# A change to a kernel

A Trainium2 kernel in Tile. Each change is traced through the code before it is run; then its result is given, and at the end why.

## The inputs

From the reference program:

~~~python
D_MODEL = 1024
BATCH = 1
SEQ = 1024
DEPTH = 1
CTX_LEN = 256
GRID_W = 64
N_HEADS = 16
N_KV_HEADS = 4
GROUP = N_HEADS // N_KV_HEADS
HEAD_DIM = D_MODEL // N_HEADS
ATTN_WIDTH = N_HEADS * HEAD_DIM
KV_WIDTH = N_KV_HEADS * HEAD_DIM
WINDOW = 128
Q_BLOCK = 128
ROPE_BASE = 10000.0
CONV_WIDTH = D_MODEL
CONV_SIZE = 3
N_EXPERTS = 16
EXPERT_FF = D_MODEL
CAPACITY_FACTOR = 2
N_MOD = 6
IN_WIDTH = ATTN_WIDTH + 2 * KV_WIDTH + 3 * CONV_WIDTH + 2 * D_MODEL
EPS = 1e-6
NEG_INF = -1e30
kernel_name = "hybrid_gated_swa_shortconv_ecmoe_dit"
_drawn_inputs = setup_inputs
def setup_inputs(seed: int = 0) -> dict:
    key = jax.random.key(seed)
    ks = jax.random.split(key, 20)
    f32 = jnp.float32
    def nrm(k, shape, scale):
        return jax.random.normal(k, shape, f32) * scale
    return {
        'x': nrm(ks[0], (BATCH, SEQ, D_MODEL), 1.0),
        'c': nrm(ks[1], (BATCH, D_MODEL), 1.0),
        'ctx': nrm(ks[2], (BATCH, CTX_LEN, D_MODEL), 1.0),
        'c_ctx': nrm(ks[3], (D_MODEL,), 1.0),
        'w_mod': nrm(ks[4], (DEPTH, D_MODEL, N_MOD * D_MODEL), 0.5 * D_MODEL ** -0.5),
        'b_mod': nrm(ks[5], (DEPTH, N_MOD * D_MODEL), 0.02),
        'norm1_g': 1.0 + nrm(ks[6], (DEPTH, D_MODEL), 0.02),
        'w_in': nrm(ks[7], (DEPTH, D_MODEL, IN_WIDTH), D_MODEL ** -0.5),
        'attn_sink': nrm(ks[8], (DEPTH, N_KV_HEADS, GROUP), 0.5),
        'conv_w': nrm(ks[9], (DEPTH, CONV_SIZE, CONV_WIDTH), CONV_SIZE ** -0.5),
        'w_proj_attn': nrm(ks[10], (DEPTH, ATTN_WIDTH, D_MODEL), ATTN_WIDTH ** -0.5),
        'w_proj_conv': nrm(ks[11], (DEPTH, CONV_WIDTH, D_MODEL), CONV_WIDTH ** -0.5),
        'w_out': nrm(ks[12], (DEPTH, D_MODEL, D_MODEL), D_MODEL ** -0.5),
        'norm2_g': 1.0 + nrm(ks[13], (DEPTH, D_MODEL), 0.02),
        'w_router': nrm(ks[14], (DEPTH, D_MODEL, N_EXPERTS), D_MODEL ** -0.5),
        'w_exp_gate': nrm(ks[15], (DEPTH, N_EXPERTS, D_MODEL, EXPERT_FF), D_MODEL ** -0.5),
        'w_exp_up': nrm(ks[16], (DEPTH, N_EXPERTS, D_MODEL, EXPERT_FF), D_MODEL ** -0.5),
        'w_exp_down': nrm(ks[17], (DEPTH, N_EXPERTS, EXPERT_FF, D_MODEL), EXPERT_FF ** -0.5),
        'final_norm_g': 1.0 + nrm(ks[18], (D_MODEL,), 0.02),
    }
def setup_inputs(seed=0):
    import zlib
    import numpy as np
    out = dict(_drawn_inputs(seed))
    spreads = {}
    factors = {'ctx': 15.206,
     'b_mod': 2.909,
     'norm1_g': 6.835,
     'attn_sink': 8.0,
     'norm2_g': 43.393,
     'final_norm_g': 8.52,
     'c_ctx': 4.507}
    for name, (base, spread) in spreads.items():
        noise = np.random.default_rng([zlib.crc32(name.encode()), seed]).standard_normal(out[name].shape)
        drawn = base * np.exp(spread * noise) if base else spread * noise
        out[name] = jnp.asarray(drawn.astype(out[name].dtype))
    for name, factor in factors.items():
        out[name] = (out[name] * factor).astype(out[name].dtype)
    return out
~~~

## The kernel

This version passes the check below. Parts that the changes do not touch are left out, as marked.

~~~python
from contextlib import ExitStack, nullcontext
import concourse.bass as bass
import concourse.tile as tile
from concourse import mybir
from concourse._compat import with_exitstack
from concourse.masks import make_identity
F32 = mybir.dt.float32
FR = mybir.dt.float32r
BF = mybir.dt.bfloat16
I32 = mybir.dt.int32
AF = mybir.ActivationFunctionType
OP = mybir.AluOpType
PSUM = bass.MemoryType.PSUM
DRAM = bass.MemoryType.DRAM
T, D, L = 1024, 1024, 256
NT, NK = T // 128, D // 128
# ... lines 17 to 22 left out
def hybrid_layer(ctx, tc, x, c, cx, c_ctx, w_mod, b_mod, norm1_g, w_in, attn_sink, conv_w,
# ... lines 24 to 37 left out
    consts = ctx.enter_context(tc.tile_pool(name="consts", bufs=1))
# ... lines 39 to 73 left out
    stage_cm = tc.tile_pool(name="stage", bufs=1)
    stage = stage_cm.__enter__()
# ... lines 76 to 80 left out
    X = {}
# ... lines 82 to 111 left out
    rows = stage.tile([48, 128], F32, name="gs", bufs=2)
# ... lines 113 to 135 left out
    sf = stage.tile([128, 2, NK], F32, name="sf")
# ... lines 137 to 143 left out
    mA = stage.tile([128, NK, 2], F32, name="mA")
    mS = stage.tile([128, NK, 2], F32, name="mS")
    cols = stage.tile([128, 48], F32, name="cols")
    bsc1 = stage.tile([128, NK], F32, name="bsc1")
    sink = stage.tile([128, H], F32, name="sink")
    nsink = stage.tile([128, H], F32, name="nsink")
    ones = consts.tile([128, 1], F32, name="ones")
    onehot = consts.tile([128, 4], F32, name="onehot")
    jsh = mc.tile([128, 10], I32, name="jsh")
    ksh = mc.tile([128, 8], F32, name="ksh")
    def small_tables():
# ... lines 155 to 163 left out
        for i in range(3):
            nc.vector.tensor_scalar(onehot[:, i:i + 1], ones, float(i == 1), None, op0=OP.mult)
# ... lines 166 to 170 left out
    def raw_tile():
        return stage.tile([128, 1024], F32, name="raw", bufs=3)
    def split(src_ap, shape):
        raw = raw_tile()
        hi = stage.tile([128, 1024], FR, name="whi", bufs=2)
        lo = stage.tile([128, 1024], FR, name="wlo", bufs=2)
        nc.sync.dma_start(out=raw.rearrange("p (a b) -> p a b", a=shape), in_=src_ap)
        nc.scalar.copy(out=hi, in_=raw)
# ... lines 179 to 184 left out
    ss = stage.tile([128, 10], F32, name="ss")
    rr = stage.tile([128, 10], F32, name="rr")
# ... lines 187 to 200 left out
    def mod_split(n, h):
        odd = n % 2
        wh = (xcp if odd else qk).tile([128, 4, 256], FR, name=("t1", "xt")[odd], bufs=2)
        wl = stage.tile([128, 4, 256], FR, name="wlo", bufs=2) if odd else qk.tile([128, 4, 256], FR, name=("kh", "kl")[h])
        raw = wms[n][:, h * 4:h * 4 + 4]
        nc.scalar.copy(out=wh, in_=raw)
# ... lines 207 to 250 left out
    def modulate_part(pt, k, hf):
        if k % 4 == 0:
            for hl in range(2):
                X[hl, k // 4, hf] = hxp.tile([128, 4, 512], FR, name=f"x{hl}{k // 4}{hf}")
        modulate(pt, k, X[0, k // 4, hf][:, k % 4], X[1, k // 4, hf][:, k % 4], 0)
# ... lines 256 to 262 left out
    def gate_half(blk, half, st):
        if half == 1 and blk + 1 < 2 * NK:
            gate_load(blk + 1)
        wh, wl = st[blk]
        pf = psB() if "alone" in st and half == 1 else psF()
        ts = slice(half * 512, half * 512 + 512)
        for k in range(NK):
            mm3(wh[:, k], wl[:, k], [(pf, X[0, k // 4, half][:, k % 4], X[1, k // 4, half][:, k % 4])],
# ... lines 271 to 273 left out
        gs = stage.tile([128, 512], F32, name="gs", bufs=2)
        nc.scalar.copy(out=gs, in_=pf)
# ... lines 276 to 284 left out
    def wpart_load(c0, k2):
        raw = raw_tile() if k2 < 3 else stage.tile([128, 1024], F32, name="whi", bufs=2)
# ... lines 287 to 291 left out
    def wgroup_split(k2, raw):
        w = qk.tile([128, 2, 2, 512], FR, name=f"wq{k2}")
        nc.scalar.copy(out=w[:, 0], in_=raw)
# ... lines 295 to 335 left out
    def kv_post(pa, ci, t0):
# ... lines 337 to 340 left out
        nc.scalar.copy(out=v2[:, :, :, 0], in_=pv)
# ... lines 342 to 345 left out
        if ci:
            kr = qk.tile([128, 2, 8, HD], F32, name="t1", bufs=2)[:, :, 0:G]
            nc.scalar.copy(out=kr, in_=pk)
# ... lines 349 to 352 left out
        for t in range(2):
            krb = kr[:, t, :, None, :].to_broadcast([128, G, 2, HD])
            nc.scalar.copy(out=kh[:, t], in_=krb)
            nc.vector.tensor_tensor(out=kl[:, t], in0=krb, in1=kh[:, t].bitcast(F32), op=OP.subtract)
        for t in range(2):
            for hl, kx in ((0, kh), (1, kl)):
# ... lines 359 to 362 left out
                eng = nc.vector.tensor_copy if hl else nc.scalar.copy
# ... lines 364 to 366 left out
    def q_post(pa, qg, t0):
        qr = rope_pair(pa.rearrange("p t (h d) -> p t h d", h=8), 8, t0)
        q2 = qk.tile([128, 2, 8, 2, HD], FR, name="q2")
        nc.scalar.copy(out=q2[:, :, :, 0], in_=qr)
        nc.vector.tensor_tensor(out=q2[:, :, :, 1], in0=qr, in1=q2[:, :, :, 0].bitcast(F32), op=OP.subtract)
        for t in range(2):
            for gg in range(2):
# ... lines 374 to 378 left out
                eng = nc.vector.tensor_copy if gg else nc.scalar.copy
                eng(out=qs, in_=pt.bitcast(F32))
                nc.scalar.dma_start(out=qd[qg * 2 + gg, t0 + t], in_=qs.bitcast(F32))
    def mod_row(n, w_tile, acc_tile, more=False):
        def load(k):
            row, k = n + 2 + k // NK, k % NK
            w = w_tile()
            nc.gpsimd.dma_start(out=w, in_=w_mod[k * 128:(k + 1) * 128, row * 1024:row * 1024 + 1024])
# ... lines 387 to 391 left out
        for k in range(NK):
            w = rws.pop(0)
            nc.gpsimd.tensor_scalar(w, w, sf[:, 0, k:k + 1], 1.0, op0=OP.mult, op1=OP.mult)
            if k:
                if k == 1:
                    acc = acc_tile()
                nc.gpsimd.tensor_tensor(out=acc, in0=w, in1=first if k == 1 else acc, op=OP.add)
            else:
                first = w
            if k == NK - 1:
                nc.gpsimd.dma_start(out=rowp[n], in_=acc)
# ... lines 403 to 408 left out
    acc = [acc_pair(psA()), acc_pair(psA())]
    def step(k, pairs):
        for a in pairs:
            for t in range(2):
                nat_part(acc[a][:, t], wg, hx(0), hx(1), 2 * a + t, k)
    with tc.manual_schedule(engines={mybir.EngineType.PE, mybir.EngineType.DVE, mybir.EngineType.Activation}):
# ... lines 415 to 470 left out
        acc.append(acc_pair(one_tile()))
# ... lines 472 to 479 left out
    kv_post(acc[0], 0, 0)
# ... lines 481 to 486 left out
    lates = [lambda: kv_post(acc[1], 0, 2), lambda: kv_post(acc[2], 0, 4)]
# ... lines 488 to 521 left out
    class Unit:
# ... lines 523 to 569 left out
        def turn(self, ci):
# ... lines 571 to 575 left out
            nc.scalar.copy(out=th, in_=pt)
            nc.vector.tensor_tensor(out=tl, in0=pt, in1=th.bitcast(F32), op=OP.subtract)
            self.th[ci] = (th, tl)
        def values(self, ci):
# ... lines 580 to 585 left out
            if ci == last:
                g, i, po = self.g, self.i, self.po
                ot = at.tile([64, 512], F32, name="ot", bufs=3)
                nc.scalar.copy(out=ot, in_=po[64:128])
# ... lines 590 to 592 left out
    def x_sums(ks):
# ... lines 594 to 611 left out
        for n in range(2):
            hi = stage.tile([128, 2, 512], FR, name="whi", bufs=2)
            lo = stage.tile([128, 2, 512], FR, name="wlo", bufs=2)
            rv = r[n].rearrange("p (a b) -> p a b", a=2)
            nc.scalar.copy(out=hi, in_=rv)
# ... lines 617 to 623 left out
    def parts_of(src, hi, lo):
        nc.scalar.copy(out=hi, in_=src)
        nc.vector.tensor_tensor(out=lo, in0=src, in1=hi.bitcast(F32), op=OP.subtract)
# ... lines 627 to 636 left out
    def pool_work():
        for n in range(1, 4):
            yield from mod_row(n, w_tile, lambda: osp.tile([128, 1024], F32, name="acc"), n < 3)
# ... lines 640 to 643 left out
    def o_sums(ks):
        o1, o2 = osp.tile([128, 2, 512], F32, name="acc"), osp.tile([128, 2, 512], F32, name="w", bufs=2)
# ... lines 646 to 649 left out
        hi, lo = (stage.tile([128, 2, 512], FR, name=nm, bufs=2) for nm in ("whi", "wlo"))
        parts_of(o1, hi, lo)
# ... lines 652 to 695 left out
    def mp_slot(i):
        return mp.tile([128, 1024], F32, name=f"mp{i}")
# ... lines 698 to 710 left out
    def spread_row(dst, src):
        nc.sync.dma_start(out=dst[0:1], in_=src)
        for hf in range(2):
            hs = slice(hf * 512, hf * 512 + 512)
            pt = psT()
            nc.tensor.matmul(pt, lhsT=ones[0:1].to_broadcast([1, 128]), rhs=dst[0:1, hs], start=True, stop=True)
            nc.scalar.copy(out=dst[:, hs], in_=pt)
# ... lines 718 to 734 left out
    def split2(src, hi, lo):
        nc.scalar.copy(out=hi, in_=src)
        tt(out=lo, in0=src, in1=hi.bitcast(F32), op=OP.subtract)
        return hi, lo
    def split_big(src):
        return split2(src, *[stage.tile([128, 8, 128], FR, name=nm, bufs=2) for nm in ("whi", "wlo")])
    class Pair:
# ... lines 742 to 771 left out
        def quad(self, q):
            b = self.b
            i, hs, p, u = ((0, h1, b[0], self.u2), (1, h0, b[1], self.u2), (1, h1, self.p57, self.u2), (0, h0, b[3], None))[q]
            if self.kind == 0:
                if q == 0:
                    st["cs"] = [mp_slot(0), mp_slot(1)]
                o_ = st["cs"][i][:, hs]
                if u is None:
                    nc.scalar.copy(out=o_, in_=p)
# ... lines 781 to 783 left out
            if self.kind < 3:
                o_ = st["cs" if self.kind == 1 else "y"][i][:, hs]
# ... lines 786 to 797 left out
        def conv(self, i, part):
            if part == 0:
                if i == 0:
                    st["y"] = [mp_slot(2), mp_slot(3)]
                self.cw = [cols[:, 24 + s * 8 + self.m + 4 * i:25 + s * 8 + self.m + 4 * i] for s in range(3)]
            z, o_, cw = st["cs"][i], st["y"][i], self.cw
            if part == 0:
                nc.scalar.activation(out=o_, in_=z, func=AF.Copy, scale=cw[1])
                nc.vector.scalar_tensor_tensor(out=o_[:, 1:], in0=z[:, :-1], scalar=cw[0], in1=o_[:, 1:], op0=OP.mult, op1=OP.add)
            else:
                nc.vector.scalar_tensor_tensor(out=o_[:, :-1], in0=z[:, 1:], scalar=cw[2], in1=o_[:, :-1], op0=OP.mult, op1=OP.add)
        def signal_load(self, q):
            i, hs = ((0, h1), (1, h0), (1, h1), (0, h0))[q]
            if self.n < NP - 1 or q < 2:
                g = stage.tile([128, 512], F32, name="gs", bufs=2)
            else:
                if q == 2:
                    self.g = stage.tile([128, 2, 512], F32, name="wlo", bufs=2)
                g = self.g[:, q % 2]
            nc.sync.dma_start(out=g, in_=gd[1, self.m + 4 * i, :, hs])
            self.sig[q] = g
        def signal(self, q):
            nc.scalar.activation(out=self.sig[q], in_=self.sig[q], func=AF.Sigmoid)
    def two(t):
        return t.rearrange("p (a b) -> p a b", a=2)
    def o_load(ks):
        st["o"] = ks, [two(mp_slot(7)), two(mp_slot(5))]
        o_rows(nc.sync, ks, *st["o"][1])
    def o_split():
        o_ = st["o"][1][0]
        st["op"] = two(mp_slot(6)).bitcast(FR), o_.bitcast(FR)
        parts_of(o_, *st["op"])
    def o_out():
        sums_out(0, st["o"][0], 0, *st["op"])
        sums_out(0, st["o"][0], 1, st["o"][1][1])
    def y_out(m):
        for i in range(2):
            nc.sync.dma_start(out=yd[m + 4 * i], in_=st["y"][i])
    def y_split():
        y = two(st["y"][0])
        st["yp"] = two(mp_slot(6)).bitcast(FR), y.bitcast(FR)
        parts_of(y, *st["yp"])
    def y_sums_out(m):
        sums_out(1, m, 0, *st["yp"])
        sums_out(1, m, 1, two(st["y"][1]))
    takes = (("t1", (tx, "t1")), ("t3", (tx, "t3")), ("b11", (0, 0)), ("b22", (1, 1)), ("t4", (tx, "t4")), ("t2", (tx, "t2")), ("b21", (1, 0)))
    opsets = [{nm: X[nm] for nm in ("t1", "t2", "t3", "t4")}, {}, {}]
    for kh, th in ((0, 0), (1, 0), (1, 1)):
        opsets[0][f"b{kh + 1}{th + 1}"] = [X[hl, kh, th] for hl in range(2)]
    def op_load(which, j):
        nm, at_ = takes[j]
        if nm[0] == "t":
            hi, lo = (tx.tile([128, 4, 512], FR, name=f"{nm}{hl}") for hl in range(2))
            n = ("t1", "t3", "t4", "t2").index(nm)
            src = [sums[which][n, hl] for hl in range(2 if n < 2 else 1)]
        else:
            kh, th = at_
            hi, lo = (hxp.tile([128, 4, 512], FR, name=f"x{hl}{kh}{th}") for hl in range(2))
            ts = slice(th * 512, th * 512 + 512)
            if which:
                src = [yd[kh * 4:kh * 4 + 4, :, ts].rearrange("k p f -> p k f")]
            else:
                src = [od[kh * 512:kh * 512 + 512, ts].rearrange("(k p) f -> p k f", p=128)]
        for v, d in zip((hi, lo) if len(src) == 2 else (lo,), src):
            nc.sync.dma_start(out=v.bitcast(F32), in_=d)
        opsets[which + 1][nm] = [hi, lo]
    def op_split(which, j):
        hi, lo = opsets[which + 1][takes[j][0]]
        for ks in (slice(0, 2), slice(2, 4)):
            nc.scalar.copy(out=hi[:, ks], in_=lo[:, ks].bitcast(F32))
            tt(out=lo[:, ks], in0=lo[:, ks].bitcast(F32), in1=hi[:, ks].bitcast(F32), op=OP.subtract)
    st, prev = {}, None
    mps = [None] * NK
    turn = {}
    def at_turn(n, slot, f):
        turn.setdefault(n * 7 + slot, []).append(f)
    for which, n in ((0, 12), (1, 16)):
        for j in range(7):
            at_turn(n - 1, j + 1, lambda which=which, j=j: op_load(which, j))
            if j > 1:
                at_turn(n - 1, j + (5 if (which, j) == (0, 2) else 4), lambda which=which, j=j: op_split(which, j))
    for m in range(4):
        n = 3 * m + 3
        at_turn(n, 2, lambda m=m: y_out(m))
# ... lines 882 to 887 stand in the diff
        nc.sync.dma_start(out=acc, in_=rowp[n])
        nc.sync.dma_start(out=br, in_=b_mod[:, (n + 2) * 1024:(n + 3) * 1024].rearrange("o (h f) -> (o h) f", h=2))
# ... lines 890 to 900 stand in the diff
    def row_out():
# ... lines 902 to 910 stand in the diff
        at_turn(0, b + 4, o_split)
        at_turn(0, b + 5, o_out)
    def gate_rows(p):
        for i in range(2):
            m = p + 4 * i
            mps[m] = mp_slot((0, 4, 2, 6)[p] + i)
            nc.sync.dma_start(out=mps[m], in_=gd[0, m])
    def gate_sigmoid(p):
        for i in range(2):
            nc.scalar.activation(out=mps[p + 4 * i], in_=mps[p + 4 * i], func=AF.Sigmoid)
    for p in range(4):
        at_turn(12 + p, 1, lambda p=p: gate_rows(p))
        at_turn(12 + p, 5, lambda p=p: gate_sigmoid(p))
    rtc = stage.tile([128, 2, NK], F32, name="rtc")
    wr = stage.tile([128, NK, E], F32, name="wr")
    wrg = stage.tile([128, NK, 2, E], FR, name="wrg")
    bb = stage.tile([128, E], F32, name="bb")
    def router_load():
        nc.sync.dma_start(out=wr, in_=w_router.rearrange("(k p) e -> p k e", p=128))
        nc.sync.dma_start(out=rtc, in_=rowd[1:3].rearrange("j (k p) -> p j k", p=128))
    at_turn(13, 2, router_load)
    wo_raw = {}
    def wo_load(j, t):
        k = KO[j]
        nc.sync.dma_start(out=t, in_=w_out[k * 128:(k + 1) * 128])
        wo_raw[j] = t
    woh, wol = [None] * NK, [None] * NK
    def out_weight(j):
        k = KO[j]
        both = hxp.tile([128, 2, 1024], FR, name=("x000", "x100", "x011", "x111", "x101", "x001", "x010", "x110")[j])
        woh[k], wol[k] = both[:, 0], both[:, 1]
        nc.scalar.copy(out=woh[k], in_=wo_raw[j])
        tt(out=wol[k], in0=wo_raw[j], in1=woh[k].bitcast(F32), op=OP.subtract)
    def wo_whi(j):
        wo_load(j, stage.tile([128, 1024], F32, name="whi", bufs=2))
    def early_signals():
        cur.signal_load(2)
        cur.signal_load(3)
    at_turn(NP - 1, 1, lambda: wo_load(3, raw_tile()))
    at_turn(NP - 1, 2, lambda: wo_whi(2))
    for j, nxt_ in enumerate((4, 6, None, 7)):
        at_turn(NP - 1, 3 + j, lambda j=j: out_weight(j))
        if nxt_:
            at_turn(NP - 1, 3 + j, lambda j=nxt_: wo_load(j, raw_tile()))
        else:
            at_turn(NP - 1, 3 + j, lambda: wo_whi(5))
            at_turn(NP - 1, 3 + j, early_signals)
    at_turn(NP - 1, 6, lambda: out_weight(4))
    KO = (0, 4, 1, 5, 2, 6, 3, 7)
    in_order = tc.manual_schedule(engines={mybir.EngineType.PE, mybir.EngineType.DVE, mybir.EngineType.Activation,
                                           mybir.EngineType.Pool, mybir.EngineType.SP})
    in_order.__enter__()
    cur = Pair(0)
    cur.sums13()
    cur.split22()
    for n in range(NP):
        cur.banks()
        nxt = None
        last = n == NP - 1
        for slot in range(7):
            cur.product(slot)
            if slot == 0:
                cur.split11()
                if last:
                    for j in range(2):
                        wo_load(j, raw_tile())
                if n == 0:
                    cur.sums24()
                if not last:
                    nxt = Pair(n + 1)
                cur.s5 = tmp()
                nc.scalar.copy(out=cur.s5, in_=cur.b[0])
                if prev:
                    prev.quad(0)
                    prev.quad(1)
                    if prev.kind == 4:
                        prev.signal_load(2)
                        prev.signal_load(3)
            elif slot == 1:
                if prev and prev.kind < 4:
# ... lines 991 to 994 left out
            elif slot == 2:
                cur.s1 = tmp()
                nc.scalar.copy(out=cur.s1, in_=cur.b[3])
# ... lines 998 to 1036 left out
    def merged_hi(m, qs):
        for q in qs:
            nc.scalar.copy(out=mh[q][m // 4][:, m % 4], in_=mps[m][:, q * 256:(q + 1) * 256])
# ... lines 1040 to 1065 left out
    rp_cm = tc.tile_pool(name="rp", bufs=1, side="right")
    rp = rp_cm.__enter__()
    g1r = stage.tile([128, 1024], F32, name="wlo", bufs=2)
    bcast_row(g1r, rowd[0:1])
    sh2r = stage.tile([128, 1024], F32, name="whi", bufs=2)
    g2nr = stage.tile([128, 1024], F32, name="whi", bufs=2)
    bcast_row(sh2r, rowd[1:2])
    bcast_row(g2nr, rowd[2:3])
    ss2 = rp.tile([128, NT], F32, name="ss2")
    r2 = rp.tile([128, NT], F32, name="r2")
    aux = rp.tile([128, NT, E, 5], BF, name="aux")
    t128 = rp.tile([128, NT], BF, name="t128")
    slot = rp.tile([128, 128], BF, name="slot")
# ... lines 1079 to 1104 left out
    def square(t, x1t, pa, cs, acc):
        nc.scalar.activation(out=pa[:, cs], in_=x1t[:, cs], func=AF.Square, accum_out=acc)
# ... lines 1107 to 1115 left out
    def turn_x1(x1t, k0, kn):
# ... lines 1117 to 1119 left out
        eng = nc.scalar.copy if k0 % 8 == 0 else nc.vector.tensor_copy
        xT = stage.tile([128, 4, 128], F32, name="gs", bufs=2)
        eng(out=xT[:, 0:kn], in_=pt.rearrange("p (a b) -> p a b", a=kn))
        return [xT[:, j] for j in range(kn)]
    def turn_split(x1t):
        lo = stage.tile([128, NK, 128], FR, name="wlo", bufs=2)
        xT = []
        for kk in (slice(0, 4), slice(4, 8)):
# ... lines 1128 to 1132 left out
            hi = stage.tile([128, 4, 128], FR, name="gs", bufs=2)
            nc.scalar.copy(out=hi, in_=ptv)
# ... lines 1135 to 1137 left out
    def logits(xT):
# ... lines 1139 to 1142 left out
        lT = stage.tile([2 * E, 128], F32, name="lT")
        nc.scalar.copy(out=lT, in_=pl)
# ... lines 1145 to 1165 left out
    def repeat(t):
# ... lines 1167 to 1170 left out
        nc.scalar.copy(out=tru[:, ts], in_=pair[:, ts].bitcast(BF).rearrange("p (n a) -> p n a", a=2)[:, :, 1])
    def router_row():
# ... lines 1173 to 1175 left out
        bc = stage.tile([E, 1], F32, name="bc")
        nc.vector.tensor_copy(out=bc, in_=pl[0:E, 0:1])
        nc.vector.tensor_tensor(out=wr, in0=wr, in1=rtc[:, 1, :, None].to_broadcast([128, NK, E]), op=OP.mult)
        nc.scalar.copy(out=wrg[:, :, 0], in_=wr)
# ... lines 1180 to 1185 left out
    def tables():
        rc = stage.tile([128, 152], F32, name="gs", bufs=2)
# ... lines 1188 to 1192 left out
        rt0 = stage.tile([128, 2, 128], F32, name="gs", bufs=2)
# ... lines 1194 to 1317 left out
        mo.tile(shape, FR, name=nm)
# ... lines 1319 to 1338 left out
    def wunit():
# ... lines 1340 to 1345 left out
        nc.scalar.copy(out=hi, in_=raw)
# ... lines 1347 to 1393 left out
    posm = rp.tile([128, NT, E], BF, name="posm")
# ... lines 1395 to 1424 left out
    idxs = rp.tile([128, E], I32, name="idxs")
    gates = rp.tile([128, E], F32, name="gates")
# ... lines 1427 to 1453 left out
    def transpose_split(src, n):
        h_ = mo.tile([128, NK, 128], FR, name=n + "h", bufs=1)
        l_ = mo.tile([128, NK, 128], FR, name=n + "l", bufs=1)
        for kk in range(2):
# ... lines 1458 to 1463 left out
            nc.scalar.copy(out=h_[:, ks], in_=ptv)
# ... lines 1465 to 1527 left out
    for e in range(E):
# ... lines 1529 to 1542 left out
        if e == E - 2:
            identb = mo.tile([128, 128], BF, name="part", bufs=8)
            nc.scalar.copy(out=identb, in_=ident)
# ... lines 1546 to 1556 left out
    for t in range(NT):
        x2.append(mp_slot(t))
        nc.sync.dma_start(out=x2[t], in_=md[t * 128:(t + 1) * 128])
    yt = [mo.tile([128, 1024], FR, name="part", bufs=8) for _ in range(2)]
    for s in range(2):
        hs = slice(s * 512, s * 512 + 512)
        nc.scalar.copy(out=yt[0][:, hs], in_=ye[:, hs])
# ... lines 1564 to 1597 left out
def _tables():
    import numpy as np
    row = np.repeat(np.arange(T // 64, dtype=np.float32), 64)
    col = np.tile(np.arange(64, dtype=np.float32), T // 64)
    inv = (np.float32(10000.0) ** (-np.arange(16, dtype=np.float32) / np.float32(16))).astype(np.float32)
    ar, ac = row[:, None] * inv[None], col[:, None] * inv[None]
# ... lines 1604 to 1647 left out
~~~

## The check

Each version is built for the chip and then run in the instruction-level simulator with its race detector on. The run must end, and the outputs must be finite and agree with the reference within bounds. A version can fail by a data race, a semaphore race, a deadlock, NaN or inf, wrong values, a read of memory that it has not written, or a refusal by the build. The simulator fills memory that was never written with NaN and refuses most reads of bytes that still belong to an earlier tile. Tile gives a tile its slot at its first write; tiles of one tag take their slots in the order in which the code first writes them, while other ready work may be reordered; a deadlock over slots is found when the kernel is built.

## Change 1, to the kernel above

~~~diff
--- before.py
+++ after.py
@@ -882,6 +882,8 @@
         at_turn(n, 5, lambda: sums_of(nc.vector, *map(two, st["y"])))
         at_turn(n + 1, 0, y_split)
         at_turn(n + 1, 1, lambda m=m: y_sums_out(m))
+    onehotr = stage.tile([128, 4], FR, name="onehotr")
+    nc.scalar.copy(out=onehotr, in_=onehot)
     def row_load(n):
         acc = mp_slot(4)
         br, nr = (stage.tile([128, 512], F32, name="gs", bufs=2)[0:2] for i in range(2))
@@ -890,11 +892,17 @@
         if n == 2:
             nc.sync.dma_start(out=nr, in_=norm2_g.rearrange("o (h f) -> (o h) f", h=2))
         st["row"] = n, acc, br, nr
+    def row_split():
+        n, acc, br, nr = st["row"]
+        st["rp"] = mp_slot(7).bitcast(FR), acc.bitcast(FR)
+        parts_of(acc, *st["rp"])
     def row_total():
         n, acc, br, nr = st["row"]
         pf = psT()[0:2]
         for hf in range(2):
-            nc.tensor.matmul(pf, lhsT=onehot[:, 1 - hf:3 - hf], rhs=acc[:, hf * 512:hf * 512 + 512], start=(hf == 0), stop=(hf == 1))
+            for p in range(2):
+                nc.tensor.matmul(pf, lhsT=onehotr[:, 1 - hf:3 - hf], rhs=st["rp"][p][:, hf * 512:hf * 512 + 512],
+                                 start=(hf + p == 0), stop=(hf + p == 2))
         tt(out=br, in0=pf, in1=br, op=OP.add)
         if n == 2:
             nc.vector.scalar_tensor_tensor(out=br, in0=br, scalar=1.0, in1=nr, op0=OP.add, op1=OP.mult)
@@ -902,9 +910,10 @@
         n, acc, br, nr = st["row"]
         nc.sync.dma_start(out=rowd[n].rearrange("(h f) -> h f", h=2), in_=br)
     for n in range(4):
-        at_turn(2 * n, 6, lambda n=n: row_load(n))
-        at_turn(2 * n + 2, 2, row_total)
-        at_turn(2 * n + 2, 5, row_out)
+        at_turn(2 * n + 2, 6, lambda n=n: row_load(n))
+        at_turn(2 * n + 3, 6, row_split)
+        at_turn(2 * n + 4, 2, row_total)
+        at_turn(2 * n + 4, 5, row_out)
     for ks, b in ((2, 0), (3, 10)):
         at_turn(0, b, lambda ks=ks: o_load(ks))
         at_turn(0, b + 3, lambda: sums_of(nc.vector, *st["o"][1]))
~~~

### Trace

1. The hunks, in order.
 - Hunk 1 adds tile `onehotr`, `[128, 4]` FR in pool `stage` (own tag, bufs=1), and a ScalarE copy of the whole of `onehot` into it.
 - Hunk 2 adds `row_split`: `mp_slot(7)` viewed as FR takes the high part, and `acc` (`mp_slot(4)`) viewed as FR takes the low part.
 - Hunk 2 also turns two fp32 matmuls into `pf = psT()[0:2]` into four FR matmuls.
 - Hunk 3 moves `row_load` from turn 2n slot 6 to turn 2n+2 slot 6, adds `row_split` at turn 2n+3 slot 6, and moves `row_total` and `row_out` to turn 2n+4, slots 2 and 5.

2. The copy `nc.scalar.copy(out=onehotr, in_=onehot)`. Its input is the full tile, declared `onehot = consts.tile([128, 4], F32, name="onehot")`: columns 0, 1, 2, 3, or 16 bytes per partition. The printed writer, inside `small_tables`, is `for i in range(3): nc.vector.tensor_scalar(onehot[:, i:i + 1], ones, float(i == 1), ...)`.
 - i=0 writes column 0 with 0.0.
 - i=1 writes column 1 with 1.0.
 - i=2 writes column 2 with 0.0, and the loop ends.
 Does column 3 get a value? This loop does not give it one. Before the change the only printed reader was `lhsT=onehot[:, 1 - hf:3 - hf]`: hf=0 takes columns 1:3 and hf=1 takes columns 0:2. The passing version therefore never needed column 3 there. Lines 155 to 163 and 166 to 170 of that part are left out; no printed line fills column 3. On the printed lines, the copy reads 4 bytes in each of 128 partitions that nothing has written. `consts` has bufs=1 and the tag is the tile's own, so no earlier tile of that tag supplies them.

3. Does it matter that column 3 of `onehotr` is never used afterwards? The new matmuls take `onehotr[:, 1 - hf:3 - hf]`, again columns 1:3 and 0:2, so column 3 never enters a product. The output values would not carry the NaN. The check nevertheless names a read of memory that was not written as a failure by itself, and the copy is an executed ScalarE instruction whose access pattern names column 3. The unused destination does not remove the read.

4. Accumulation flags in `row_total`. The (hf, p) order is (0,0), (0,1), (1,0), (1,1), with hf+p = 0, 1, 1, 2. `start` is true only on the first and `stop` only on the last. This is one group in one `pf`, as the Trainium skill's PSUM page asks: the first matmul clears the written bits and the rest add. For hf=0 the stationary columns are (1, 0), so row 0 of `pf` gets the partition sum selected by column 1. Column 1 is all ones, so this is the sum over 128 partitions of the first 512 columns. For hf=1 the columns are (0, 1), and row 1 gets the second half. The values are hi + lo, so the sum equals the old fp32 one closely; 1.0 and 0.0 survive the FR conversion exactly. Sound.

5. Operands of `row_split`. `parts_of(src, hi, lo)` runs a ScalarE copy of `acc` into `mp_slot(7)`, then a VectorE subtract `out=lo, in0=src, in1=hi.bitcast(F32)` with `lo` being the same bytes as `src`. Both operands advance element for element at the same address, and `o_split` has the same form. The Trainium skill warns of in-place hazards for partly overlapping single-source operations; this is a two-source subtract at exact overlap. Both matmul inputs are then FR, written by engines as FR. All operands are in SBUF, and `pf` spans 2 partitions by 512 fp32, one bank. Legal.

6. Does `mp_slot(7)` clash? Keys are turn*7+slot. `o_load` takes mp7 and mp5 at keys 0 and 10, and `o_out` ends at keys 5 and 15. The rows run as follows.
 - n=0: load 20, split 27, total 30, out 33.
 - n=1: load 34, split 41, total 44, out 47.
 - n=3: load 62, split 69, total 72, out 75.
 `gate_rows` takes mp4 at key 13*7+1 = 92 and mp6/mp7 at key 106. `y_split` uses mp6 only. Each mp7 and mp4 lifetime ends before the next first write in code order, so no slot cycle arises from these tags.

7. The `gs` tag (bufs=2) holds `br` from load to `row_out`, and for n=2 also `nr` from load to `row_total`. The last release moves from key 61 to key 75, turn 10. The `signal_load` users of `gs` belong to kind 4 by the printed `prev.kind == 4`; the exact turn of their first loads lies in left-out lines. The gate rows at turns 12 to 15 precede them in the printed schedule, so the two spans look apart.

8. Consumers of `rowd`. `router_load` reads `rowd[1:3]` at key 93; `row_out` for n=1 and n=2 is at keys 47 and 61. `rowd[0:1]` is read after the loop. `rowp[n]` is read later than before, so its Pool producer gains time. That part of the change keeps order.

9. Placement of the copy: it stands before `in_order`, as `small_tables` is a function called in left-out lines; the ScalarE copy depends on the VectorE writes through the tile, and Tile orders them. The order cannot supply a value for column 3.

10. Weighing. The schedule move, the split and the four matmuls hold. The one fault is in hunk 1: a four-column read of a tile whose printed writer fills three. It does not depend on schedule and comes before the pair loop begins. The forecast is a refusal at that copy for reading bytes never written; the remaining doubt is a fill of column 3 in an unseen line.

Verdict before the run: it reads memory that it has not written, or goes out of bounds (chance of passing: 9 in 100).

### Result

The version read memory that it had not written, or went out of bounds.

~~~text
RuntimeError: Attempt to read data for sbuf tensor onehot_171 (id: 25) accessed memory that's partially uninitialized
~~~

## Trying a fix

Steps 2 and 3 found this fault: the message's `onehot_171` is the `onehot` tile, whose unwritten column 3 the whole-tile copy into `onehotr` reads. The repair confines the copy to columns 0:3, all that the matmul slices 1:3 and 0:2 need.

~~~diff
--- before.py
+++ after.py
@@ -884,5 +884,5 @@
         at_turn(n + 1, 1, lambda m=m: y_sums_out(m))
     onehotr = stage.tile([128, 4], FR, name="onehotr")
-    nc.scalar.copy(out=onehotr, in_=onehot)
+    nc.scalar.copy(out=onehotr[:, 0:3], in_=onehot[:, 0:3])
     def row_load(n):
         acc = mp_slot(4)
~~~

The copy now reads exactly the three columns that the loop writes, and both stationary slices lie inside them. Space and schedule are unchanged. The first fault stopped the run early, so the later rows, the shared `mp_slot(7)` and the longer use of `gs` have not yet been exercised; their keys look disjoint. The float32r matmuls passed the build. That leaves a modest doubt over left-out users of those tags. Chance of passing: 87 in 100.

The patched version passed the check.

The run confirms that the bounded copy cures the fault: every byte it reads has been written. It also shows that the moved rows, the split and the four matmuls pass together, though no run tested them apart. The patched version was not run on a chip. The patch adds no order and gives up nothing of the change. Widening the loop to `range(4)` would be another place to mend.

## Why change 1 failed

The deciding rule comes from the check and the message: an engine copy that reads bytes never written fails, whether or not the result is used. Before the change, the slice `onehot[:, 1 - hf:3 - hf]` protected these lines, because it never selected the padding. On a chip the copy would carry stale bytes into a column that no matmul selects, so by the code the outputs would be unharmed.

The trace in hindsight. The forecast was right. Step 2 decided it, and step 3 rightly held that the unused destination does not remove the read.

Step 6 has a false statement: "`y_split` uses mp6 only". It also writes its low part into `st["y"][0]`, which is `mp_slot(2)`. This does not touch mp4 or mp7.

The keys in steps 6, 7 and 8 recount correctly.

Step 7 rested on left-out lines for when the kind 4 `signal_load` calls begin. Step 6 rested on left-out lines too, for any other users of the `mp4` and `mp7` tags. The first result closes the doubt about an unseen fill of column 3.

To carry over. When a change copies or converts a whole tile that was formerly read only in slices, compare the columns its writers fill with the declared shape, because padding that no slice selected is now read.
